# A change to a kernel

A Trainium2 kernel in Tile for eight cores. Each change is traced through the code before it is run; then its result is given, and at the end why.

## The inputs

From the reference program:

~~~python
D_MODEL = 2048
BATCH = 1
SEQ = 512
DEPTH = 1
HEAD_DIM = D_MODEL // 16
N_HEADS_MOBA = 6
N_HEADS_FOX = 6
N_HEADS_MEM = 4
W_MOBA = N_HEADS_MOBA * HEAD_DIM
W_FOX = N_HEADS_FOX * HEAD_DIM
W_MEM = N_HEADS_MEM * HEAD_DIM
MIX_WIDTH = W_MOBA + W_FOX + W_MEM
IN_WIDTH = 4 * W_MOBA + 4 * W_FOX + N_HEADS_FOX + 2 * W_MEM
N_MEM = 256
MOBA_BLOCK = 256
MOBA_TOPK = 3
MOBA_Q_CHUNK = 16
FOX_Q_BLOCK = 128
T5_BUCKETS = 32
T5_MAX_DIST = 128
EPS = 1e-6
NEG = -1e30
kernel_name = "hybrid_moba_fox_memory_parallel_heads"
_drawn_inputs = setup_float32
def setup_float32(seed: int = 0) -> dict:
    key = jax.random.key(0)
    ks = jax.random.split(key, 11)
    f32 = jnp.float32
    x = jax.random.normal(ks[0], (BATCH, SEQ, D_MODEL), f32)
    mem = jax.random.normal(ks[1], (BATCH, N_MEM, D_MODEL), f32)
    w_in = jax.random.normal(ks[2], (DEPTH, D_MODEL, IN_WIDTH), f32) * D_MODEL ** -0.5
    b_forget = 2.0 + 0.5 * jax.random.normal(ks[3], (DEPTH, N_HEADS_FOX), f32)
    w_mem_kv = jax.random.normal(ks[4], (DEPTH, D_MODEL, 2 * W_MEM), f32) * D_MODEL ** -0.5
    w_out = jax.random.normal(ks[5], (DEPTH, MIX_WIDTH, D_MODEL), f32) * MIX_WIDTH ** -0.5
    g_pre = 1.0 + 0.1 * jax.random.normal(ks[6], (DEPTH, D_MODEL), f32)
    g_post = 1.0 + 0.1 * jax.random.normal(ks[7], (DEPTH, D_MODEL), f32)
    g_mem = 1.0 + 0.1 * jax.random.normal(ks[8], (DEPTH, D_MODEL), f32)
    rel_bias = 0.5 * jax.random.normal(ks[9], (N_HEADS_MOBA, T5_BUCKETS), f32)
    return {"x": x, "mem": mem, "w_in": w_in, "b_forget": b_forget, "w_mem_kv": w_mem_kv,
            "w_out": w_out, "g_pre": g_pre, "g_post": g_post, "g_mem": g_mem,
            "rel_bias": rel_bias}
def setup_float32(seed=0):
    import zlib
    import numpy as np
    out = dict(_drawn_inputs(seed))
    spreads = {}
    factors = {'g_mem': 2.897}
    for name, (base, spread) in spreads.items():
        noise = np.random.default_rng([zlib.crc32(name.encode()), seed]).standard_normal(out[name].shape)
        drawn = base * np.exp(spread * noise) if base else spread * noise
        out[name] = jnp.asarray(drawn.astype(out[name].dtype))
    for name, factor in factors.items():
        out[name] = (out[name] * factor).astype(out[name].dtype)
    return out
def setup_inputs():
    return {k: jnp.asarray(v).astype(jnp.bfloat16) for k, v in setup_float32(0).items()}
~~~

## The kernel

This version passes the check below.

~~~python
import math
import numpy as np
import concourse.bass as bass
from concourse import mybir
from concourse.libnrt import PhysicalAddress, get_dma_mask_from_physical, logical_to_physical_core_id
BF16 = mybir.dt.bfloat16
F32 = mybir.dt.float32
ACT = mybir.ActivationFunctionType
ALU = mybir.AluOpType
S, D, DH = 512, 2048, 128
KT = D // 128
NT = S // 128
EPS = 1e-6
BIG = 1e30
SCALE = DH ** -0.5
NKEY = (256, 256, 384, 512)
GROUPS = [list(range(8))]
def input_shard_spec():
    return {}
def _bucket(d):
    n = max(d, 0)
    if n < 16:
        return n
    nf = np.float32(n)
    large = 16 + int(np.float32(np.log(nf / np.float32(16)) / np.float32(math.log(8.0))) * np.float32(16))
    return min(large, 31)
def _constants():
    import ml_dtypes
    bf = ml_dtypes.bfloat16
    ident = np.eye(128, dtype=np.float32)
    tri = np.tril(np.ones((128, 128)))
    maskd = np.where(tri > 0, 0.0, BIG)
    mask = np.zeros((128, 2, 256), np.float32)
    mask[:, 0, :128] = maskd
    mask[:, 0, 128:] = BIG
    mask[:, 1, 128:] = maskd
    selw = np.zeros((128, 136), np.float32)
    selw[np.arange(128), 8 * (np.arange(128) % 16) + 7] = 1.0
    grp = (np.arange(128)[:, None] // 8 == np.arange(128)[None, :] // 8).astype(np.float32) / D
    ncum = np.zeros((128, 256), np.float32)
    ncum[:, :128] = -np.triu(np.ones((128, 128)))
    ncum[:, 128:] = -1.0
    strip = np.zeros((33, 768), np.float32)
    for m in range(768):
        d = 511 - m
        if d < 0:
            strip[32, m] = BIG
        else:
            strip[_bucket(d), m] = -1.0
    fox = np.concatenate([mask.reshape(128, 512), ncum], axis=1).astype(bf)
    return ident.astype(bf), ident[::-1].astype(bf), fox, selw.astype(bf), grp, strip.astype(bf)
def kernel(tc, ins, outs):
    import contextlib
    nc = tc.nc
    out = outs[0]
    x, mem, w_in, w_kv, w_out = ins["x"], ins["mem"], ins["w_in"], ins["w_mem_kv"], ins["w_out"]
    g_pre, g_post, g_mem, rel_bias, b_forget = ins["g_pre"], ins["g_post"], ins["g_mem"], ins["rel_bias"], ins["b_forget"]
    id_np, flip_np, fox_np, sel_np, grp_np, strip_np = _constants()
    id_d = nc.inline_tensor(id_np, name="id_const")
    flip_d = nc.inline_tensor(flip_np, name="flip_const")
    fox_d = nc.inline_tensor(fox_np, name="fox_const")
    sel_d = nc.inline_tensor(sel_np, name="sel_const")
    grp_d = nc.inline_tensor(grp_np, name="grp_const")
    strip_d = nc.inline_tensor(strip_np, name="strip_const")
    strip_scratch = nc.dram_tensor("strip_scratch", [6, 768], BF16)
    with (
        tc.sbuf_pool(name="const", bufs=1) as const,
        tc.sbuf_pool(name="big", bufs=1) as big,
        tc.sbuf_pool(name="work", bufs=2) as work,
        tc.sbuf_pool(name="soft", bufs=4) as soft,
        tc.sbuf_pool(name="stat", bufs=4) as stat,
        tc.psum_pool(name="ps", bufs=1) as psum,
        tc.manual_schedule(),
    ):
        turn = {"t": 0, "S": 0, "P": 0, "o": 0}
        banks = {
            "t": ("t0", "t1"),
            "S": ("s0", "s1", "m0", "t1", "t0", "a2", "s1", "t1"),
            "P": ("t0", "a2", "t1", "m0", "t0", "a2", "t0", "a2"),
            "o": ("t1", "m0", "s0", "a1") + 3 * ("s0", "a1", "a0", "s1"),
        }
        def bank(kind, shape, dtype, name):
            if kind in turn:
                turn[kind] += 1
                kind = banks[kind][(turn[kind] - 1) % len(banks[kind])]
            return psum.tile(shape, dtype, name=name, tag=kind)
        ident_t = const.tile([128, 128], BF16, name="ident")
        ident = ident_t[:]
        relw = const.tile([33, 6], BF16, name="relw")
        strip_c = const.tile([33, 768], BF16, name="strip_c")
        strip_s = const.tile([6, 768], BF16, name="strip_s")
        grow = [const.tile([16, 128], BF16, name=f"grow{i}") for i in range(2)]
        gT = const.tile([128, 32], F32, name="gT")
        warm = const.tile([128, 512], BF16, name="warm")
        ones_b = const.tile([128, 128], BF16, name="ones_b")
        nhalf = const.tile([128, 2], F32, name="nhalf")
        flip_t = const.tile([128, 128], BF16, name="flip")
        flip = flip_t[:]
        fox_t = const.tile([128, 768], BF16, name="fox_c")
        mask = fox_t[:, 0:512].rearrange("p (a n) -> p a n", a=2)
        ncum = fox_t[:, 512:768]
        sel_t = const.tile([128, 136], BF16, name="selw")
        grp_t = const.tile([128, 128], F32, name="grp")
        grpf = grp_t[:]
        junk1 = const.tile([128, 1], F32, name="junk1")
        dum = const.tile([1, 64], BF16, name="dum")
        fz = const.tile([128, 2, NT], F32, name="fz")
        bfg = const.tile([128, 2], BF16, name="bfg")
        gpost = const.tile([128, 256], BF16, name="gpost")
        xres = const.tile([128, NT, 256], BF16, name="xres")
        xh = [[big.tile([128, 2, 1024], BF16, name=f"xh{h}{a}") for a in range(2)] for h in range(2)]
        wqa = big.tile([128, 8, 256], BF16, name="wqa")
        wqb = big.tile([128, 8, 256], BF16, name="wqb")
        wk = big.tile([128, KT, 256], BF16, name="wk")
        wv = big.tile([128, KT, 264], BF16, name="wv")
        wf = big.tile([128, KT, 6], BF16, name="wf")
        wg = big.tile([128, KT, 256], BF16, name="wg")
        wo = big.tile([128, 2, D], BF16, name="wo")
        mn = big.tile([128, 2, D], BF16, name="mn")
        mT = big.tile([128, KT, 256], BF16, name="mT")
        hT = big.tile([128, KT, S], BF16, name="hT")
        half = [hT[:, :, h * 256:(h + 1) * 256] for h in range(2)]
        qT = [big.tile([128, 2, 256], BF16, name=f"qT{h}") for h in range(2)]
        kT = big.tile([128, 2, S], BF16, name="kT")
        vt = [big.tile([128, 256], BF16, name=f"v{t}") for t in range(NT)]
        gate = big.tile([128, 2, S], F32, name="gate")
        yT = [big.tile([128, 2, 128], BF16, name=f"yT{t}") for t in range(NT)]
        nbias = [big.tile([128, 2, NKEY[t]], F32, name=f"nbias{t}") for t in range(NT)]
        recv = [big.tile([128, 8, 256], BF16, name=f"recv{t}") for t in range(2)] + [big.tile([128, D], BF16, name="recv2")]
        mine = big.tile([128, 256], BF16, name="mine")
        recv3 = [big.tile([128, D // 2], BF16, name=f"recv3{i}") for i in range(2)]
        fin = [big.tile([128, 8, 256], BF16, name=f"fin{t}") for t in range(NT)]
        bias_r = big.tile([128, 2, 640], BF16, name="bias_r")
        carry = big.tile([128, 2], F32, name="carry")
        rstd = big.tile([128, NT], F32, name="rstd")
        bc = big.tile([128, S], F32, name="bc")
        def ld(dst, src, **kw):
            nc.sync.dma_start(out=dst, in_=src, **kw)
        def load_x(h, a, engine, w=1024, i=0):
            c = a * 1024 + i * w
            engine.dma_start(out=xh[h][a][:, :, i * w:(i + 1) * w], in_=x[0, h * 256:(h + 1) * 256, c:c + w].rearrange("(t p) d -> p t d", p=128))
        def cols(src, col, n, k0=0, k1=KT):
            return src[0, k0 * 128:k1 * 128, bass.ds(col, n)].rearrange("(k p) c -> p k c", p=128)
        load_x(0, 0, nc.scalar, 512, 0)
        nc.scalar.dma_start(out=grow[0][:], in_=g_pre[0, :].rearrange("(k p) -> k p", p=128))
        nc.scalar.dma_start(out=ident, in_=id_d[:, :])
        load_x(0, 0, nc.scalar, 512, 1)
        load_x(0, 1, nc.scalar, 512, 0)
        nc.vector.memset(warm[:], 0.0)
        nc.vector.memset(relw[:], 1.0)
        nc.gpsimd.dma_start(out=grow[1][:], in_=g_mem[0, :].rearrange("(k p) -> k p", p=128))
        nc.gpsimd.dma_start(out=strip_c[:], in_=strip_d[:, :])
        nc.gpsimd.dma_start(out=relw[0:32, :], in_=rel_bias[:, :].rearrange("o b -> b o"), allow_slow_non_contiguous=True)
        nc.vector.memset(nhalf[:], -0.5)
        nc.vector.memset(ones_b[:], 1.0)
        nc.scalar.activation(out=junk1[:], in_=nhalf[:, 0:1], func=ACT.Exp)
        nc.gpsimd.memset(kT[:, :, 256:], 0.0)
        nc.gpsimd.memset(vt[2][:], 0.0)
        nc.gpsimd.memset(vt[3][:], 0.0)
        pw = bank("m0", [128, 512], F32, "pw")
        for i in range(6):
            nc.tensor.matmul(pw[:], lhsT=warm[:, 0:128], rhs=warm[:], start=True, stop=True)
        pid = nc.partition_id()
        i3 = pid % 3
        m2 = pid % 2
        is_mem = (9 - pid) >> 3
        is_fox = (pid + 3) >> 3
        def within(v, hi):
            return nc.s_assert_within(v, 0, hi, skip_runtime_bounds_check_because="sum of role offsets over the eight core indices")
        qcol = within(i3 * 256 + is_mem * 6150 + is_fox * 3072, 6406)
        gcol = within(i3 * 256 + 2304 + is_mem * 4358 + is_fox * 3072, 6918)
        vcol = within(i3 * 256 + 1536 + is_fox * 3072, 5888)
        kcol = within(i3 * 256 + 768 + is_fox * 3072, 5888)
        orow = within(i3 * 256 + is_mem * 1536 + is_fox * 768, 1792)
        nc.gpsimd.dma_start(out=bfg[:], in_=b_forget[0:1, bass.ds(i3 * 2, 2)].broadcast_to([128, 2]), allow_slow_non_contiguous=True)
        load_x(0, 1, nc.sync, 512, 1)
        ld(wqa[:], cols(w_in, qcol, 256, 0, 8))
        for a in range(2):
            ld(wqb[:, 4 * a:4 * a + 4, :], cols(w_in, qcol, 256, 8 + 4 * a, 12 + 4 * a))
        ld(wf[:], w_in[0, :, 6144:6150].rearrange("(k p) c -> p k c", p=128), allow_slow_non_contiguous=True)
        nc.gpsimd.tensor_copy(wv[:, :, 256:258], wf[:, :, bass.ds(i3 * 2, 2)])
        def gains(i):
            pg0 = bank("m0", [128, 16], BF16, "pg0")
            nc.tensor.transpose(pg0[:], grow[i][:], ident[0:16, 0:16])
            nc.vector.tensor_copy(gT[:, 16 * i:16 * i + 16], pg0[:])
        def strips():
            for c, b in enumerate(("s1", "m0")):
                pstrip = bank(b, [6, 512], F32, "pstrip")
                nc.tensor.matmul(pstrip[:, :384], lhsT=relw[:], rhs=strip_c[:, c * 384:(c + 1) * 384], start=True, stop=True)
                nc.vector.tensor_copy(strip_s[:, c * 384:(c + 1) * 384], pstrip[:, :384])
        def transpose_group(src, dstT, g0, a, kk, b="t", evac=True):
            pt = bank(b, [128, 4, 256], BF16, "pt")
            for i in range(4):
                for t in range(2):
                    nc.tensor.transpose(pt[:, i, t * 128:(t + 1) * 128], src[:, t, (kk + i) * 128:(kk + i + 1) * 128], ident)
            def finish():
                for i in range(4):
                    k = a * 8 + kk + i
                    if kk:
                        nc.scalar.activation(out=dstT[:, k, :], in_=pt[:, i, :], func=ACT.Copy, scale=gT[:, g0 + k:g0 + k + 1])
                    else:
                        nc.vector.tensor_scalar(out=dstT[:, k, :], in0=pt[:, i, :], scalar1=gT[:, g0 + k:g0 + k + 1], scalar2=None, op0=ALU.mult)
            if evac:
                finish()
            return finish
        def transpose_part(src, dstT, g0, a):
            for kk in range(0, 8, 4):
                transpose_group(src, dstT, g0, a, kk)
        def mean_square_part(part, ms, a):
            junk = work.tile([128, 1024], BF16, name="junk", tag="junk", bufs=1)
            nc.scalar.activation(out=junk[:], in_=part[:, 0, :], func=ACT.Square, scale=D ** -0.5, accum_out=ms[:, a, 0:1])
            junk = work.tile([128, 1024], BF16, name="junkv", tag="junkv", bufs=1)
            nc.vector.tensor_tensor_reduce(out=junk[:], in0=part[:, 1, :], in1=part[:, 1, :], scale=1.0 / D, scalar=0.0, op0=ALU.mult, op1=ALU.add, accum_out=ms[:, a, 1:2])
        def make_rstd(ms, out):
            nc.gpsimd.tensor_tensor(out=out, in0=ms[:, 0, :], in1=ms[:, 1, :], op=ALU.add)
            nc.gpsimd.tensor_scalar(out=out, in0=out, scalar1=EPS, scalar2=None, op0=ALU.add)
            nc.gpsimd.tensor_tensor(out=out, in0=out, in1=nhalf[:], op=ALU.pow)
        def split2(src, shape, name):
            hi = stat.tile(shape, BF16, name=f"{name}_hi", tag=f"{name}_hi", bufs=2)
            nc.vector.tensor_copy(hi[:], src)
            lo = stat.tile(shape, BF16, name=f"{name}_lo", tag=f"{name}_lo", bufs=2)
            nc.vector.tensor_tensor(out=lo[:], in0=src, in1=hi[:], op=ALU.subtract)
            return hi, lo
        def make_bc(src, n, dst):
            parts = split2(src, [128, n], f"rs{n}")
            ps = bank("m0", [128, 512], F32, "psbc")
            for t in range(n):
                for i in range(2):
                    nc.tensor.matmul(ps[:, t * 128:(t + 1) * 128], lhsT=parts[i][:, t:t + 1].to_broadcast([128, 128]), rhs=ident, start=i == 0, stop=i == 1, skip_group_check=True)
            nc.scalar.copy(dst, ps[:, :n * 128])
        def wslice(w, k, h):
            if w is None:
                w, k = (wqa, k) if k < 8 else (wqb, k - 8)
            return w[:, k, h * 128:(h + 1) * 128]
        def proj_head(w, src, h, n=256, ps=None, ks=(0, KT)):
            if ps is None:
                ps = bank("a", [128, n], F32, "pproj")
            for k in range(*ks):
                nc.tensor.matmul(ps[:], lhsT=wslice(w, k, h), rhs=src[:, k, :n], start=k == 0, stop=k == KT - 1, skip_group_check=True)
            return ps
        def proj_v(src, ps, n=256):
            for a in range(2):
                for t in range(2):
                    for k in range(8 * a, 8 * a + 8):
                        nc.tensor.matmul(ps[t][:, :n], lhsT=src[:, k, t * 128:(t + 1) * 128], rhs=wv[:, k, 0:n], start=k == 0, stop=k == KT - 1)
        def evac_v(ps, t0, rs, forget=None):
            for t in range(2):
                if forget is not None:
                    nc.vector.scalar_tensor_tensor(out=forget[:, :, t0 + t], in0=ps[t][:, 256:258], scalar=rs[:, t:t + 1], in1=bfg[:], op0=ALU.mult, op1=ALU.add)
                nc.scalar.activation(out=vt[t0 + t][:], in_=ps[t][:, :256], func=ACT.Copy, scale=rs[:, t:t + 1])
        def gate_z(ps, hf, h):
            r = slice(hf * 256, (hf + 1) * 256)
            z = work.tile([128, 256], F32, name="z", tag="z", bufs=4)
            nc.vector.tensor_tensor(out=z[:], in0=ps[:], in1=bc[:, r], op=ALU.mult)
            th = work.tile([128, 256], F32, name="th", tag="th", bufs=4)
            nc.scalar.activation(out=th[:], in_=z[:], func=ACT.Tanh, scale=0.5)
            return lambda: nc.vector.scalar_tensor_tensor(out=gate[:, h, r], in0=th[:], scalar=1.0, in1=z[:], op0=ALU.add, op1=ALU.mult)
        def scores(t):
            n, hf = NKEY[t], t // 2
            ps = []
            for h in range(2):
                s = bank("S", [128, 512], F32, "s")
                q = qT[hf][:, h, (t % 2) * 128:(t % 2 + 1) * 128]
                nc.tensor.matmul(s[:, :n], lhsT=q, rhs=kT[:, h, :n], start=True, stop=True)
                sb = soft.tile([128, 512], F32, name="sb", tag="sb", bufs=2)
                nm = stat.tile([128, 1], F32, name="nm", tag="nm")
                nc.vector.tensor_tensor_reduce(out=sb[:, :n], in0=s[:, :n], in1=nbias[t][:, h, :], scale=1.0, scalar=3.0e38, op0=ALU.add, op1=ALU.min, accum_out=nm[:])
                p = soft.tile([128, 512], BF16, name="p", tag="p", bufs=4)
                sm = stat.tile([128, 1], F32, name="sm", tag="sm")
                nc.scalar.activation(out=p[:, :n], in_=sb[:, :n], func=ACT.Exp, bias=nm[:], scale=-1.0, accum_out=sm[:])
                ps.append((p, sm))
            return ps
        def normalise(t, ps):
            n = NKEY[t]
            rss, res = [], []
            for p, sm in ps:
                rs = stat.tile([128, 1], F32, name="rs", tag="rs")
                nc.vector.reciprocal(rs[:], sm[:])
                rss.append(rs)
            for (p, sm), rs in zip(ps, rss):
                pn = soft.tile([128, 512], BF16, name="pn", tag="pn")
                nc.vector.tensor_scalar(out=pn[:, :n], in0=p[:, :n], scalar1=rs[:], scalar2=None, op0=ALU.mult)
                res.append(pn)
            return res
        def p_transpose(t, pns):
            jn = NKEY[t] // 128
            pT = work.tile([128, 2, 4, 128], BF16, name="pT", tag="pT", bufs=4)
            for h in range(2):
                pt = bank("P", [128, 4, 128], BF16, "ptp")
                for j in range(jn):
                    nc.tensor.transpose(pt[:, j, :], pns[h][:, j * 128:(j + 1) * 128], ident)
                if h:
                    nc.scalar.copy(pT[:, h, :jn, :], pt[:, :jn, :])
                else:
                    nc.vector.tensor_copy(pT[:, h, :jn, :], pt[:, :jn, :])
            return pT
        def values(t, pT, b):
            o = bank(b, [128, 2, 128], F32, "pv")
            jn = NKEY[t] // 128
            for h in range(2):
                for j in range(jn):
                    nc.tensor.matmul(o[:, h, :], lhsT=vt[j][:, h * 128:(h + 1) * 128], rhs=pT[:, h, j, :], start=j == 0, stop=j == jn - 1, skip_group_check=True)
            return lambda: nc.vector.scalar_tensor_tensor(out=yT[t][:], in0=o[:], scalar=0.5, in1=gate[:, :, t * 128:(t + 1) * 128], op0=ALU.mult, op1=ALU.mult)
        def out_part(t, osb, cs, c0=0, by="VAVA"):
            for c in cs:
                ps = bank("o", [128, 512], F32, "po")
                for h in range(2):
                    nc.tensor.matmul(ps[:], lhsT=yT[t][:, h, :], rhs=wo[:, h, c * 512:(c + 1) * 512], start=h == 0, stop=h == 1)
                dst = osb[:, (c - c0) * 512:(c - c0 + 1) * 512]
                if by[c] == "A":
                    nc.scalar.copy(dst, ps[:])
                else:
                    nc.vector.tensor_copy(dst, ps[:])
        def exchange(dst, src, sem, pattern="R (S h) n -> S (R h) n", **sizes):
            inc = cc.remote_dma_broadcast_einops(dst, src, remote_sem=sem, rearrange=pattern, sizes=sizes or None)
            cc.wait_inc(sem, inc, acquire=[dst])
        def out_proj(t, by="VAVA"):
            osb = work.tile([128, D], BF16, name="osb", tag="osb")
            out_part(t, osb, range(4), 0, by)
            if t < 2:
                exchange(recv[t][:], osb[:], cc.sems[t], "R (S h) (c n) -> S (h c) R n", c=8)
            else:
                exchange(recv[t][:], osb[:], cc.sems[t])
        def sum_bank(b):
            return bank(b, [128, 256], F32, "por")
        def sum_rows(t, po, cs=range(8)):
            for c in cs:
                src = recv[t][:, c * 256:(c + 1) * 256] if t < 3 else recv3[c // 4][:, c % 4 * 256:(c % 4 + 1) * 256]
                nc.tensor.matmul(po[:], lhsT=sel_t[:, 7 - c:135 - c], rhs=src, start=c == 0, stop=c == 7)
        def finish_rows(t, dst, po):
            junk = work.tile([128, 256], BF16, name="junk2", tag="junk2", bufs=1)
            ss = stat.tile([128, 1], F32, name="ss2", tag="ss2")
            nc.scalar.activation(out=junk[:], in_=po, func=ACT.Square, accum_out=ss[:])
            og = work.tile([128, 256], F32, name="og", tag="og")
            nc.vector.tensor_tensor(out=og[:], in0=po, in1=gpost[:], op=ALU.mult)
            r2 = stat.tile([128, 1], F32, name="r2", tag="r2")
            def scale(b="t0"):
                pg = bank(b, [128, 1], F32, "pg")
                nc.tensor.matmul(pg[:], lhsT=grpf, rhs=ss[:], start=True, stop=True)
                nc.vector.tensor_scalar(out=r2[:], in0=pg[:], scalar1=EPS, scalar2=None, op0=ALU.add)
                nc.gpsimd.tensor_tensor(out=r2[:], in0=r2[:], in1=nhalf[:, 0:1], op=ALU.pow)
            def finish():
                nc.vector.scalar_tensor_tensor(out=dst, in0=og[:], scalar=r2[:], in1=xres[:, t, :], op0=ALU.mult, op1=ALU.add)
            return scale, finish
        def out_rows(t):
            return out[0, t * 128:(t + 1) * 128, :].rearrange("(r h) (c n) -> (h c) r n", r=8, c=8)
        def share(t):
            inc = cc.remote_dma_broadcast_einops(fin[t][:], mine[:], remote_sem=cc.sems[4 + t], repeat="R p f -> S p R f")
            cc.wait_inc(cc.sems[4 + t], inc, acquire=[fin[t][:]])
        def gather_store(first, ts):
            for arm in tc.SwitchCoreId([mybir.EngineType.Pool, mybir.EngineType.SP], n=512):
                rank = arm.logical % 8
                base = arm.logical - rank
                def mask_to_zero(r):
                    here = logical_to_physical_core_id(base + r, arm.node_id_4, trn_type="TRN2")
                    there = logical_to_physical_core_id(base, arm.node_id_4, trn_type="TRN2")
                    engines = get_dma_mask_from_physical(here, there)
                    while bin(engines).count("1") > 8:
                        engines &= engines - 1
                    return engines, PhysicalAddress.from_phys(there, node_id=arm.node_id_4)
                if rank:
                    dma_mask, pa = mask_to_zero(rank)
                    for t in ts:
                        cc.remote_dma(fin[t][:, rank, :], fin[t][:, 0, :], remote_sem=cc.sems[4 + t], local_sem=cc.sems[8 + t], pid=pa.pnc, routing_id=pa.rid, dma_engine_mask=dma_mask)
                        cc.wait_inc(cc.sems[8 + t], bin(dma_mask).count("1"), acquire_for_writing=[fin[t][:, 0, :]])
                else:
                    total = sum(bin(mask_to_zero(r)[0]).count("1") for r in range(1, 8))
                    if first == 0:
                        nc.sync.dma_start(out=dum[:], in_=recv3[1][0:1, 0:64])
                    for t in range(first, ts[-1] + 1):
                        if t in ts:
                            cc.wait_inc(cc.sems[4 + t], total, acquire=[fin[t][:]])
                        nc.sync.dma_start(out=out_rows(t), in_=fin[t][:])
        def bias_moba(h):
                pb = bank(f"a{h}", [128, 512], F32, "pb")
                nc.tensor.matmul(pb[:], lhsT=flip, rhs=bias_r[:, h, 0:512], start=True, stop=True)
                pb0 = bank(("m0", "t1")[h], [128, 256], F32, "pb0")
                nc.tensor.matmul(pb0[:], lhsT=flip, rhs=bias_r[:, h, 384:640], start=True, stop=True)
                nc.scalar.copy(nbias[0][:, h, :], pb0[:])
                nc.scalar.copy(nbias[1][:, h, :], pb[:, 256:512])
                nc.scalar.copy(nbias[2][:, h, :], pb[:, 128:512])
                nc.vector.tensor_copy(nbias[3][:, h, :], pb[:])
        def bias_mem():
            for t in range(NT):
                nc.gpsimd.memset(nbias[t][:, :, 0:256], 0.0)
                if NKEY[t] > 256:
                    nc.gpsimd.memset(nbias[t][:, :, 256:], BIG)
        def fox_nlf(fz):
            az = stat.tile([128, 2, NT], F32, name="az", tag="az")
            nc.vector.tensor_scalar(out=az[:], in0=fz[:], scalar1=-1.0, scalar2=None, op0=ALU.mult)
            nc.vector.tensor_tensor(out=az[:], in0=az[:], in1=fz[:], op=ALU.max)
            nc.scalar.activation(out=az[:], in_=az[:], func=ACT.Exp, scale=-1.0)
            nc.scalar.activation(out=az[:], in_=az[:], func=ACT.Ln, bias=1.0)
            nlf = stat.tile([128, 2, NT], F32, name="nlf", tag="nlf")
            nc.vector.tensor_scalar(out=nlf[:], in0=fz[:], scalar1=0.0, scalar2=None, op0=ALU.min)
            nc.vector.tensor_tensor(out=nlf[:], in0=az[:], in1=nlf[:], op=ALU.subtract)
            nc.scalar.activation(out=junk1[:], in_=nhalf[:, 0:1], func=ACT.Exp)
            return split2(nlf[:], [128, 2, NT], "nl2")
        def fox_bias(hf, parts):
            psc = bank(("m0", "t1")[hf], [128, 2, 256], F32, "psc")
            for h in range(2):
                for i in range(2):
                    for t in range(2):
                        nc.tensor.matmul(psc[:, h, t * 128:], lhsT=parts[i][:, h, 2 * hf + t:2 * hf + t + 1].to_broadcast([128, 128]), rhs=ncum[:, :256 - 128 * t], start=i == 0 and t == 0, stop=i == 1 and t == 1, skip_group_check=True)
            if hf == 0:
                nc.scalar.copy(nbias[2][:, :, 0:256], psc[:])
                nc.scalar.copy(nbias[3][:, :, 0:256], psc[:])
                nc.vector.tensor_copy(carry[:], psc[:, :, 255])
                for a in range(2):
                    for h in range(2):
                        nc.vector.tensor_tensor(out=nbias[a][:, h, :], in0=psc[:, h, :], in1=mask[:, a, :], op=ALU.add)
            else:
                for h in range(2):
                    nc.vector.scalar_tensor_tensor(out=nbias[2][:, h, 256:384], in0=psc[:, h, 0:128], scalar=carry[:, h:h + 1], in1=mask[:, 0, 0:128], op0=ALU.add, op1=ALU.add)
                    nc.vector.scalar_tensor_tensor(out=nbias[3][:, h, 256:512], in0=psc[:, h, :], scalar=carry[:, h:h + 1], in1=mask[:, 1, :], op0=ALU.add, op1=ALU.add)
        def mean_squares():
            return stat.tile([128, 2, 2], F32, name="msx", tag="msx")
        def scale_q(hf, h, src):
            nc.vector.scalar_tensor_tensor(out=qT[hf][:, h, :], in0=src[:], scalar=-SCALE, in1=bc[:, hf * 256:(hf + 1) * 256], op0=ALU.mult, op1=ALU.mult)
        ms = mean_squares()
        pq = [bank(f"a{i}", [128, 256], F32, "pproj") for i in range(2)]
        f = transpose_group(xh[0][0], half[0], 0, 0, 0, "t0", evac=False)
        gains(0)
        f()
        for i in range(1, 4):
            transpose_group(xh[0][i // 2], half[0], 0, i // 2, 4 * (i % 2), ("t0", "t1", "a2", "s0")[i])
        gains(1)
        for a in range(2):
            mean_square_part(xh[0][a], ms, a)
        for k in range(KT):
            for h in range(2):
                nc.tensor.matmul(pq[h][:], lhsT=wslice(None, k, h), rhs=half[0][:, k, :], start=k == 0, stop=k == KT - 1)
            if k == 7:
                strips()
        make_rstd(ms, rstd[:, 0:2])
        qraw = [work.tile([128, 256], F32, name=f"qraw{h}", tag=f"qraw{h}", bufs=1) for h in range(2)]
        for h in range(2):
            nc.scalar.copy(qraw[h][:], pq[h][:])
        nc.gpsimd.dma_start(out=strip_scratch[:, :], in_=strip_s[:])
        sap = strip_scratch[bass.ds(i3 * 2, 2), :]
        def load_halves(w, src, col):
            for a in range(2):
                ld(w[:, 8 * a:8 * a + 8, 0:256], cols(src, col, 256, 8 * a, 8 * a + 8))
        ld_dummy = [dum[:], id_d[0:1, 0:64]]
        pv01 = [bank(f"s{t}", [128, 512], F32, "pv01") for t in range(2)]
        rstd_m = big.tile([128, 2], F32, name="rstd_m")
        bc_m = big.tile([128, 256], F32, name="bc_m")
        with tc.If(pid >= 2) as c1:
            load_halves(wv, w_in, vcol)
            proj_v(half[0], pv01, 258)
        with c1.Else():
            for t in range(2):
                ld(mn[:, t, :], mem[0, t * 128:(t + 1) * 128, :])
            ms_m = mean_squares()
            for a in range(2):
                transpose_part(mn[:, :, a * 1024:(a + 1) * 1024], mT, 16, a)
                mean_square_part(mn[:, :, a * 1024:(a + 1) * 1024], ms_m, a)
            make_rstd(ms_m, rstd_m[:])
            bias_mem()
        load_x(1, 0, nc.sync)
        load_x(1, 1, nc.sync)
        ld(bias_r[:], bass.AP(tensor=sap.tensor, offset=sap.offset, ap=[[1, 128], [768, 2], [1, 640]]))
        ms = mean_squares()
        turn_x = 0
        for a in range(2):
            mean_square_part(xh[1][a], ms, a)
            for kk in range(0, 8, 4):
                transpose_group(xh[1][a], half[1], 0, a, kk, ("t0", "t1", "a2", "t0")[turn_x])
                turn_x += 1
        make_rstd(ms, rstd[:, 2:4])
        ld(flip, flip_d[:, :])
        ld(fox_t[:], fox_d[:, :])
        pv23 = [bank(f"a{t}", [128, 512], F32, "pv23") for t in range(2)]
        with tc.If(pid >= 2) as c1:
            load_halves(wk, w_in, kcol)
            proj_v(half[1], pv23, 258)
            evac_v(pv01, 0, rstd[:, 0:2], fz)
        with c1.Else():
            load_halves(wv, w_kv, m2 * 256 + 512)
            proj_v(mT, pv23)
        pk = [bank(f"s{h}", [128, S], F32, "pk") for h in range(2)]
        pq1 = bank("a2", [128, 2, 256], F32, "pq1")
        with tc.If(pid >= 2) as c1:
            evac_v(pv23, 2, rstd[:, 2:4], fz)
            for _ in range(2):
                ld(*ld_dummy)
            proj_head(wk, hT, 0, S, pk[0])
            make_bc(rstd[:], NT, bc[:])
            parts = fox_nlf(fz)
            for h in range(2):
                scale_q(0, h, qraw[h])
            proj_head(wk, hT, 1, S, pk[1])
            for h in range(2):
                nc.vector.tensor_tensor(out=kT[:, h, :], in0=pk[h][:], in1=bc[:], op=ALU.mult)
        with c1.Else():
            load_halves(wk, w_kv, m2 * 256)
            evac_v(pv23, 0, rstd_m)
            make_bc(rstd_m[:], 2, bc_m[:])
            for h in range(2):
                proj_head(wk, mT, h, ps=pk[h][:, 0:256])
                nc.vector.tensor_tensor(out=kT[:, h, :256], in0=pk[h][:, :256], in1=bc_m[:], op=ALU.mult)
            make_bc(rstd[:], NT, bc[:])
            for h in range(2):
                scale_q(0, h, qraw[h])
        with tc.If(pid >= 5) as c1:
            for hf in range(2):
                fox_bias(hf, parts)
        with c1.Else():
            with tc.If(pid >= 2):
                for h in range(2):
                    bias_moba(h)
        for h in range(2):
            proj_head(None, half[1], h, ps=pq1[:, h, :])
        ld(wg[:], cols(w_in, gcol, 256))
        ld(wo[:], w_out[0, bass.ds(orow, 256), :].rearrange("(h p) d -> p h d", p=128))
        ld(sel_t[:], sel_d[:, :])
        ld(grpf, grp_d[:, :])
        ld(gpost[:], g_post[0, :].rearrange("(c n) -> c n", c=8).unsqueeze(0).broadcast_to([16, 8, 256]))
        ld(xres[:], x[0, :, :].rearrange("(t r) (c n) -> t (r c) n", t=NT, c=8)[:, bass.ds(pid * 128, 128), :].rearrange("t p n -> p t n"))
        with tc.collective(replica_groups=GROUPS, shared_outs=[r[:] for r in recv + recv3] + [f[:] for f in fin], sems=12) as cc:
            p = [None] * NT
            pT = [None] * NT
            for t in range(2):
                p[t] = scores(t)
            for h in range(2):
                scale_q(1, h, pq1[:, h, :])
            for t in range(2):
                p[t] = normalise(t, p[t])
            def gate_bank(b):
                return bank(b, [128, 256], F32, "pgate")
            mul = [None] * 2
            y = [None] * NT
            g = gate_bank("a0")
            proj_head(wg, half[0], 0, ps=g)
            mul[0] = gate_z(g, 0, 0)
            g = gate_bank("a1")
            proj_head(wg, half[0], 1, ps=g, ks=(0, 12))
            for t in range(2):
                pT[t] = p_transpose(t, p[t])
            proj_head(wg, half[0], 1, ps=g, ks=(12, KT))
            mul[1] = gate_z(g, 0, 1)
            for t in range(2):
                y[t] = values(t, pT[t], ("s0", "s1")[t])
            for f in mul + y[:2]:
                f()
            p[2] = scores(2)
            g = gate_bank("a0")
            proj_head(wg, half[1], 0, ps=g, ks=(0, 10))
            out_proj(0, "VAVA")
            p[2] = normalise(2, p[2])
            p[3] = scores(3)
            proj_head(wg, half[1], 0, ps=g, ks=(10, KT))
            mul[0] = gate_z(g, 1, 0)
            pT[2] = p_transpose(2, p[2])
            g = gate_bank("m0")
            proj_head(wg, half[1], 1, ps=g)
            p[3] = normalise(3, p[3])
            mul[0]()
            acc = [xh[1][t][:].rearrange("p a n -> p (a n)").bitcast(F32) for t in range(2)]
            def add_rows(t, i):
                n = 1024 >> i
                src = acc[t] if i else recv[t][:].rearrange("p r n -> p (r n)")
                nc.vector.tensor_tensor(out=acc[t][:, :n], in0=src[:, :n], in1=src[:, n:2 * n], op=ALU.add)
            add_rows(0, 0)
            mul[1] = gate_z(g, 1, 1)
            osb = work.tile([128, D], BF16, name="osb", tag="osb")
            out_part(1, osb, range(3), 0, "AAAA")
            add_rows(0, 1)
            mul[1]()
            add_rows(0, 2)
            pT[3] = p_transpose(3, p[3])
            scale0, finish0 = finish_rows(0, mine[:], acc[0][:, :256])
            out_part(1, osb, (3,), 0, "AAAA")
            exchange(recv[1][:], osb[:], cc.sems[1], "R (S h) (c n) -> S (h c) R n", c=8)
            y[2] = values(2, pT[2], "t1")
            y[2]()
            y[3] = values(3, pT[3], "m0")
            y[3]()
            scale0()
            finish0()
            share(0)
            out_proj(2, "AAAA")
            for i in range(3):
                add_rows(1, i)
            osb3 = [w[:, 0:4, :].rearrange("p a n -> p (a n)") for w in (wqa, wqb)]
            for i in range(2):
                out_part(3, osb3[i], (2 * i, 2 * i + 1), 2 * i, "AAAA")
                exchange(recv3[i][:], osb3[i], cc.sems[(3, 8)[i]])
            fins = [f[:, 0, :] for f in fin]
            po = [sum_bank(b) for b in ("m0", "s0")]
            scale1, finish1 = finish_rows(1, fins[1], acc[1][:, :256])
            scale1("t0")
            finish1()
            sum_rows(2, po[0])
            scale2, finish2 = finish_rows(2, fins[2], po[0][:])
            gather_store(0, (1,))
            sum_rows(3, po[1], range(4))
            scale2("a2")
            finish2()
            sum_rows(3, po[1], range(4, 8))
            gather_store(2, (2,))
            scale3, finish3 = finish_rows(3, fins[3], po[1][:])
            scale3("t0")
            finish3()
            gather_store(3, (3,))
~~~

## The check

Each version is built for the chip and then run in the instruction-level simulator with its race detector on. The run must end, and the outputs must be finite and agree with the reference within bounds. A version can fail by a data race, a semaphore race, a deadlock, NaN or inf, wrong values, a read of memory that it has not written, or a refusal by the build. The simulator fills memory that was never written with NaN and refuses most reads of bytes that still belong to an earlier tile. Tile gives a tile its slot at its first write; tiles of one tag take their slots in the order in which the code first writes them, while other ready work may be reordered; a deadlock over slots is found when the kernel is built.

## Change 1, to the kernel above

~~~diff
--- before.py
+++ after.py
@@ -108,7 +108,10 @@
         bfg = const.tile([128, 2], BF16, name="bfg")
         gpost = const.tile([128, 256], BF16, name="gpost")
         xres = const.tile([128, NT, 256], BF16, name="xres")
-        xh = [[big.tile([128, 2, 1024], BF16, name=f"xh{h}{a}") for a in range(2)] for h in range(2)]
+        xh = [big.tile([128, 2, 1024], BF16, name=f"xh{a}") for a in range(2)]
+        xs = const.tile([128, 512], BF16, name="xs")
+        gB = const.tile([128, 512], BF16, name="gB")
+        hs = const.tile([128, 514], BF16, name="hs")
         wqa = big.tile([128, 8, 256], BF16, name="wqa")
         wqb = big.tile([128, 8, 256], BF16, name="wqb")
         wk = big.tile([128, KT, 256], BF16, name="wk")
@@ -118,8 +121,15 @@
         wo = big.tile([128, 2, D], BF16, name="wo")
         mn = big.tile([128, 2, D], BF16, name="mn")
         mT = big.tile([128, KT, 256], BF16, name="mT")
-        hT = big.tile([128, KT, S], BF16, name="hT")
-        half = [hT[:, :, h * 256:(h + 1) * 256] for h in range(2)]
+        hT = big.tile([128, 16, 514], BF16, name="hT")
+        def hcols(k, a=0, b=S):
+            c = slice(k % 4 * 128, k % 4 * 128 + 128)
+            if b - a == 128:
+                return hT[:, a // 32 + k // 4, c]
+            return hT[:].rearrange("p (t q) n -> p t q n", q=4)[:, a // 128:b // 128, k // 4, c]
+        def mcols(k, a=0, b=256):
+            return mT[:, k, a:b]
+        half = [lambda k, a=0, b=256: hcols(k, a, b), lambda k, a=0, b=256: hcols(k, 256 + a, 256 + b)]
         qT = [big.tile([128, 2, 256], BF16, name=f"qT{h}") for h in range(2)]
         kT = big.tile([128, 2, S], BF16, name="kT")
         vt = [big.tile([128, 256], BF16, name=f"v{t}") for t in range(NT)]
@@ -136,16 +146,16 @@
         bc = big.tile([128, S], F32, name="bc")
         def ld(dst, src, **kw):
             nc.sync.dma_start(out=dst, in_=src, **kw)
-        def load_x(h, a, engine, w=1024, i=0):
+        def load_x(a, engine, w=1024, i=0):
             c = a * 1024 + i * w
-            engine.dma_start(out=xh[h][a][:, :, i * w:(i + 1) * w], in_=x[0, h * 256:(h + 1) * 256, c:c + w].rearrange("(t p) d -> p t d", p=128))
+            engine.dma_start(out=xh[a][:, :, i * w:(i + 1) * w], in_=x[0, 0:256, c:c + w].rearrange("(t p) d -> p t d", p=128))
         def cols(src, col, n, k0=0, k1=KT):
             return src[0, k0 * 128:k1 * 128, bass.ds(col, n)].rearrange("(k p) c -> p k c", p=128)
-        load_x(0, 0, nc.scalar, 512, 0)
+        load_x(0, nc.scalar, 512, 0)
         nc.scalar.dma_start(out=grow[0][:], in_=g_pre[0, :].rearrange("(k p) -> k p", p=128))
         nc.scalar.dma_start(out=ident, in_=id_d[:, :])
-        load_x(0, 0, nc.scalar, 512, 1)
-        load_x(0, 1, nc.scalar, 512, 0)
+        load_x(0, nc.scalar, 512, 1)
+        load_x(1, nc.scalar, 512, 0)
         nc.vector.memset(warm[:], 0.0)
         nc.vector.memset(relw[:], 1.0)
         nc.gpsimd.dma_start(out=grow[1][:], in_=g_mem[0, :].rearrange("(k p) -> k p", p=128))
@@ -173,8 +183,12 @@
         kcol = within(i3 * 256 + 768 + is_fox * 3072, 5888)
         orow = within(i3 * 256 + is_mem * 1536 + is_fox * 768, 1792)
         nc.gpsimd.dma_start(out=bfg[:], in_=b_forget[0:1, bass.ds(i3 * 2, 2)].broadcast_to([128, 2]), allow_slow_non_contiguous=True)
-        load_x(0, 1, nc.sync, 512, 1)
+        load_x(1, nc.sync, 512, 1)
         ld(wqa[:], cols(w_in, qcol, 256, 0, 8))
+        xrow = within((pid >> 2) * 128 + 256, 384)
+        xcol = within((pid % 4) * 512, 1536)
+        ld(xs[:], x[0, bass.ds(xrow, 128), bass.ds(xcol, 512)])
+        nc.gpsimd.dma_start(out=gB[:], in_=g_pre[0:1, bass.ds(xcol, 512)].broadcast_to([128, 512]))
         for a in range(2):
             ld(wqb[:, 4 * a:4 * a + 4, :], cols(w_in, qcol, 256, 8 + 4 * a, 12 + 4 * a))
         ld(wf[:], w_in[0, :, 6144:6150].rearrange("(k p) c -> p k c", p=128), allow_slow_non_contiguous=True)
@@ -196,10 +210,14 @@
             def finish():
                 for i in range(4):
                     k = a * 8 + kk + i
+                    dst = dstT(k)
+                    src = pt[:, i, :]
+                    if len(dst.shape) == 3:
+                        src = src.rearrange("p (b r) -> p b r", r=128)
                     if kk:
-                        nc.scalar.activation(out=dstT[:, k, :], in_=pt[:, i, :], func=ACT.Copy, scale=gT[:, g0 + k:g0 + k + 1])
+                        nc.scalar.activation(out=dst, in_=src, func=ACT.Copy, scale=gT[:, g0 + k:g0 + k + 1])
                     else:
-                        nc.vector.tensor_scalar(out=dstT[:, k, :], in0=pt[:, i, :], scalar1=gT[:, g0 + k:g0 + k + 1], scalar2=None, op0=ALU.mult)
+                        nc.vector.tensor_scalar(out=dst, in0=src, scalar1=gT[:, g0 + k:g0 + k + 1], scalar2=None, op0=ALU.mult)
             if evac:
                 finish()
             return finish
@@ -236,13 +254,13 @@
             if ps is None:
                 ps = bank("a", [128, n], F32, "pproj")
             for k in range(*ks):
-                nc.tensor.matmul(ps[:], lhsT=wslice(w, k, h), rhs=src[:, k, :n], start=k == 0, stop=k == KT - 1, skip_group_check=True)
+                nc.tensor.matmul(ps[:], lhsT=wslice(w, k, h), rhs=src(k, 0, n), start=k == 0, stop=k == KT - 1, skip_group_check=True)
             return ps
         def proj_v(src, ps, n=256):
             for a in range(2):
                 for t in range(2):
                     for k in range(8 * a, 8 * a + 8):
-                        nc.tensor.matmul(ps[t][:, :n], lhsT=src[:, k, t * 128:(t + 1) * 128], rhs=wv[:, k, 0:n], start=k == 0, stop=k == KT - 1)
+                        nc.tensor.matmul(ps[t][:, :n], lhsT=src(k, t * 128, (t + 1) * 128), rhs=wv[:, k, 0:n], start=k == 0, stop=k == KT - 1)
         def evac_v(ps, t0, rs, forget=None):
             for t in range(2):
                 if forget is not None:
@@ -419,19 +437,32 @@
             nc.vector.scalar_tensor_tensor(out=qT[hf][:, h, :], in0=src[:], scalar=-SCALE, in1=bc[:, hf * 256:(hf + 1) * 256], op0=ALU.mult, op1=ALU.mult)
         ms = mean_squares()
         pq = [bank(f"a{i}", [128, 256], F32, "pproj") for i in range(2)]
-        f = transpose_group(xh[0][0], half[0], 0, 0, 0, "t0", evac=False)
+        f = transpose_group(xh[0], half[0], 0, 0, 0, "t0", evac=False)
         gains(0)
         f()
         for i in range(1, 4):
-            transpose_group(xh[0][i // 2], half[0], 0, i // 2, 4 * (i % 2), ("t0", "t1", "a2", "s0")[i])
+            transpose_group(xh[i // 2], half[0], 0, i // 2, 4 * (i % 2), ("t0", "t1", "a2", "s0")[i])
         gains(1)
         for a in range(2):
-            mean_square_part(xh[0][a], ms, a)
+            mean_square_part(xh[a], ms, a)
+        junk = work.tile([128, 512], BF16, name="junkx", tag="junkv", bufs=1)
+        nc.vector.tensor_tensor_reduce(out=junk[:], in0=xs[:], in1=xs[:], scale=1.0 / D, scalar=0.0, op0=ALU.mult, op1=ALU.add, accum_out=hs[:, 512:514].bitcast(F32))
+        nc.vector.tensor_tensor(out=xs[:], in0=xs[:], in1=gB[:], op=ALU.mult)
+        def own_rows():
+            px = bank("t0", [128, 4, 128], BF16, "pxt")
+            for j in range(4):
+                nc.tensor.transpose(px[:, j, :], xs[:, j * 128:(j + 1) * 128], ident)
+            nc.vector.tensor_copy(hs[:, 0:512], px[:].rearrange("p j r -> p (j r)"))
+            with tc.collective(replica_groups=GROUPS, shared_outs=[hT[:]], sems=1, stream="rows") as ag:
+                inc = ag.remote_dma_broadcast_einops(hT[:, 8:16, :], hs[:], remote_sem=ag.sems[0], repeat="R p n -> S p R n")
+                ag.wait_inc(ag.sems[0], inc, acquire=[hT[:, 8:16, :]])
         for k in range(KT):
             for h in range(2):
-                nc.tensor.matmul(pq[h][:], lhsT=wslice(None, k, h), rhs=half[0][:, k, :], start=k == 0, stop=k == KT - 1)
+                nc.tensor.matmul(pq[h][:], lhsT=wslice(None, k, h), rhs=half[0](k), start=k == 0, stop=k == KT - 1)
             if k == 7:
                 strips()
+            if k == 11:
+                own_rows()
         make_rstd(ms, rstd[:, 0:2])
         qraw = [work.tile([128, 256], F32, name=f"qraw{h}", tag=f"qraw{h}", bufs=1) for h in range(2)]
         for h in range(2):
@@ -453,21 +484,15 @@
                 ld(mn[:, t, :], mem[0, t * 128:(t + 1) * 128, :])
             ms_m = mean_squares()
             for a in range(2):
-                transpose_part(mn[:, :, a * 1024:(a + 1) * 1024], mT, 16, a)
+                transpose_part(mn[:, :, a * 1024:(a + 1) * 1024], mcols, 16, a)
                 mean_square_part(mn[:, :, a * 1024:(a + 1) * 1024], ms_m, a)
             make_rstd(ms_m, rstd_m[:])
             bias_mem()
-        load_x(1, 0, nc.sync)
-        load_x(1, 1, nc.sync)
         ld(bias_r[:], bass.AP(tensor=sap.tensor, offset=sap.offset, ap=[[1, 128], [768, 2], [1, 640]]))
-        ms = mean_squares()
-        turn_x = 0
-        for a in range(2):
-            mean_square_part(xh[1][a], ms, a)
-            for kk in range(0, 8, 4):
-                transpose_group(xh[1][a], half[1], 0, a, kk, ("t0", "t1", "a2", "t0")[turn_x])
-                turn_x += 1
-        make_rstd(ms, rstd[:, 2:4])
+        ssq = hT[:, 8:16, 512:514].bitcast(F32).rearrange("p (t q) o -> p t (q o)", q=4)
+        nc.vector.tensor_reduce(out=rstd[:, 2:4], in_=ssq, axis=mybir.AxisListType.X, op=ALU.add)
+        nc.gpsimd.tensor_scalar(out=rstd[:, 2:4], in0=rstd[:, 2:4], scalar1=EPS, scalar2=None, op0=ALU.add)
+        nc.gpsimd.tensor_tensor(out=rstd[:, 2:4], in0=rstd[:, 2:4], in1=nhalf[:], op=ALU.pow)
         ld(flip, flip_d[:, :])
         ld(fox_t[:], fox_d[:, :])
         pv23 = [bank(f"a{t}", [128, 512], F32, "pv23") for t in range(2)]
@@ -477,19 +502,19 @@
             evac_v(pv01, 0, rstd[:, 0:2], fz)
         with c1.Else():
             load_halves(wv, w_kv, m2 * 256 + 512)
-            proj_v(mT, pv23)
+            proj_v(mcols, pv23)
         pk = [bank(f"s{h}", [128, S], F32, "pk") for h in range(2)]
         pq1 = bank("a2", [128, 2, 256], F32, "pq1")
         with tc.If(pid >= 2) as c1:
             evac_v(pv23, 2, rstd[:, 2:4], fz)
             for _ in range(2):
                 ld(*ld_dummy)
-            proj_head(wk, hT, 0, S, pk[0])
+            proj_head(wk, hcols, 0, S, pk[0])
             make_bc(rstd[:], NT, bc[:])
             parts = fox_nlf(fz)
             for h in range(2):
                 scale_q(0, h, qraw[h])
-            proj_head(wk, hT, 1, S, pk[1])
+            proj_head(wk, hcols, 1, S, pk[1])
             for h in range(2):
                 nc.vector.tensor_tensor(out=kT[:, h, :], in0=pk[h][:], in1=bc[:], op=ALU.mult)
         with c1.Else():
@@ -497,7 +522,7 @@
             evac_v(pv23, 0, rstd_m)
             make_bc(rstd_m[:], 2, bc_m[:])
             for h in range(2):
-                proj_head(wk, mT, h, ps=pk[h][:, 0:256])
+                proj_head(wk, mcols, h, ps=pk[h][:, 0:256])
                 nc.vector.tensor_tensor(out=kT[:, h, :256], in0=pk[h][:, :256], in1=bc_m[:], op=ALU.mult)
             make_bc(rstd[:], NT, bc[:])
             for h in range(2):
@@ -556,7 +581,7 @@
             proj_head(wg, half[1], 1, ps=g)
             p[3] = normalise(3, p[3])
             mul[0]()
-            acc = [xh[1][t][:].rearrange("p a n -> p (a n)").bitcast(F32) for t in range(2)]
+            acc = [xh[t][:].rearrange("p a n -> p (a n)").bitcast(F32) for t in range(2)]
             def add_rows(t, i):
                 n = 1024 >> i
                 src = acc[t] if i else recv[t][:].rearrange("p r n -> p (r n)")
~~~

### Trace

1. The diff, hunk by hunk.
   - `xh` becomes two tiles. `xs`, `gB` [128,512] and `hs` [128,514] are new.
   - `hT` becomes [128,16,514], read through `hcols`. `mcols` wraps `mT`, and `half` holds lambdas.
   - `load_x` loses its `h` argument and covers rows 0..255 only.
   - `xrow`/`xcol` loads of `xs` and `gB` are added.
   - `transpose_group`, `proj_head` and `proj_v` call their source or destination as a function.
   - `own_rows` uses bank t0 and a collective with one semaphore, stream "rows".
   - The load, squares, transposes and `make_rstd` of rows 256..511 go. A `tensor_reduce` over `ssq` replaces them.
   - `acc` now aliases `xh[t]`.

2. Does `hcols` address one layout in both of its forms? Row tile t, feature group q = k//4 is index 4t+q, and column block k%4.
   - 128-wide form, a=0, k=0: index 0, columns 0:128. a=128, k=15: 4+3=7, columns 384:512. a=384, k=5: 12+1=13, columns 128:256.
   - Wide form, a=256, b=512, k=5: t slice 2:4, q=1, so indices 9 and 13.
   - a=0, b=512: four tiles at q, 4+q, 8+q, 12+q.
   
   Both forms agree, and no slice reaches columns 512:514.

3. Does the exchange land where `hcols` reads? Core r loads rows 256+(r>>2)*128 and features (r%4)*512, and its block goes to `hT[:, 8:16, :]` at slot R=r.
   - Core 0: index 8, t=2, q=0.
   - Core 5: index 13, rows 384..511, features 512..1023, so t=3, q=1.
   - Core 7: index 15, t=3, q=3.
   
   Inside a block, `px[:, j, :]` is the transpose of `xs[:, j*128:(j+1)*128]`, so hs columns j*128.. hold feature chunk 4q+j by row. That is k=4q+j. The largest row start is 384 and the largest column 1536; both bounds hold.

4. Are the gains and squares right? The `tensor_tensor_reduce` reads raw `xs` first, and the multiply by `gB` then overwrites it. Both are Vector instructions on the same tile, and Tile adds the waits for that overlap. `gB` holds `g_pre` at the same `xcol`, broadcast to all partitions. The old path multiplied bf16 x by a float32 copy of the bf16 gain and rounded once to bf16; the new product also rounds once, and the transpose then moves the value unchanged. Values match.

5. The sums. `hs[:, 512:514].bitcast(F32)` is one float32 per partition, where the partition is the row. Byte 1024 in `hs` and 1028*i+1024 in `hT` are multiples of 4, which satisfies the element alignment that the Trainium skill's SBUF page states. `ssq` is [128,8,1], viewed as [128,2,4]. The reduction over the last axis gives [128,2]: four feature groups for tile 2, four for tile 3. With 1/D already applied, EPS and the power -0.5 complete rstd. Partition p holds row p of the tile, as `make_bc` and `evac_v` expect.

6. Is every byte written before it is read? `hs` 0:512 comes from the copy and 512:514 from the accumulator, so all 514 columns are filled before the send. `hT[:, 0:8, 0:512]` comes from the four transpose groups (k 0..15). `hT[:, 8:16, :]` comes from eight senders. Columns 512:514 of slots 0..7 stay unwritten, and `ssq` takes only `8:16`. No unwritten read appears.

7. Can a peer's write meet a local access? Before the collective no line touches `hT[:, 8:16]`. `shared_outs=[hT[:]]` covers slots 0..7 too, which the matmuls for k=12..15 still read. The only remote destination is `hT[:, 8:16, :]`, so those reads share no bytes with it. The later readers (`ssq`, `proj_v(half[1], ...)`, `proj_head`) follow `ag.wait_inc(..., acquire=[hT[:, 8:16, :]])`.

8. Could the eight cores block one another? `own_rows` sits outside every `tc.If`, so all eight enter it. A send needs `xs`, `gB`, the px copy and the peers' readiness; none of these needs received rows. There is no cycle. The implementation behind `stream="rows"` is not printed.

9. Semaphore reuse: `ag.sems[0]` is waited for the full `inc`, so no increment of that exchange remains afterwards. The 12 semaphores of `cc` belong to a later context.

10. PSUM. px is 1 KiB in t0. The earlier t0 tile was evacuated by `f()`, and px is read by the one copy. The pq groups stay open in a0 and a1 while px is transposed in t0, so the transpose's clearing of a bank's bits cannot reach them. The removed groups used t0, t1, a2, t0 by explicit name, so the `turn` counters are unchanged. `pq1` takes a2 after the remaining a2 group, evacuated long before.

11. Operand shapes. Evacuation rearranges pt[:, i, :] to [128,2,128] to match dst. The matmul takes rhs [128,2,128] or [128,4,128] with a flat output of 256 or 512 columns. The element count and order agree, and steps beyond dim 0 lie along the partition, which the SBUF page of the Trainium skill allows. Whether the builder demands equal ranks is not printed. Stationary slices and `proj_v` stay two-dimensional.

12. Removed and reused buffers. `xh[0]` and `xh[1]` are last read by the first-half transposes and squares; `acc` writes them after the first exchange, and 2×1024 bf16 is 1024 float32, as `add_rows` needs. `junkx` shares tag junkv after the two junkv writes on the same engine. Space falls: 8 KiB of `xh` leaves and about 3.1 KiB arrives.

13. Weighing. No fault follows from the printed lines. The riskiest new access is the read of `hT[:, 8:16]`, closed by `ag.wait_inc(ag.sems[0], inc, acquire=[hT[:, 8:16, :]])`. The residual doubt is the builder's view of the three-dimensional moving operand and of the second collective stream. The forecast is that the version will pass.

Verdict before the run: it passes the check (chance of passing: 77 in 100).

### Result

The version produced NaN or inf.

~~~text
concourse.bass_interp.WorkerFailure: Worker process crashed during simulation: 2 (exit code 1), 8 (exit code 1)
Worker 2 raised bass_rust.NonfiniteError: hs_138 has 1 nan elements, 0.0015199416342412452%
(The other workers' errors are in this exception's `raised`, and on stderr.)
~~~

## Trying a fix

Worker 2 names `hs_138` with 1 NaN element, 0.00152%; 128 x 514 = 65,792 elements, and 1/65,792 is that share, so all of `hs` is likely checked as bf16, as the send of `hs[:]` reads it. Worker 8 also crashed, but its error is not printed. Columns 512:514 hold a float32 sum, written through `accum_out=hs[:, 512:514].bitcast(F32)`. Its low half is arbitrary mantissa bits; where eight particular bits are ones and the other mantissa bits are not all zero, that half reads as a bf16 NaN although the sum is finite. Trace step 5 checked alignment, not this. A repair has to carry the sum in values finite as bf16: a rounded high part and a residual. That cures sender and receiver alike. `ssq` has the same punning and changes too; `acc` is used only as float32 while aliased.

~~~diff
--- before.py
+++ after.py
@@ -447,5 +447,8 @@
             mean_square_part(xh[a], ms, a)
         junk = work.tile([128, 512], BF16, name="junkx", tag="junkv", bufs=1)
-        nc.vector.tensor_tensor_reduce(out=junk[:], in0=xs[:], in1=xs[:], scale=1.0 / D, scalar=0.0, op0=ALU.mult, op1=ALU.add, accum_out=hs[:, 512:514].bitcast(F32))
+        xsq = stat.tile([128, 1], F32, name="xsq", tag="xsq", bufs=1)
+        nc.vector.tensor_tensor_reduce(out=junk[:], in0=xs[:], in1=xs[:], scale=1.0 / D, scalar=0.0, op0=ALU.mult, op1=ALU.add, accum_out=xsq[:])
+        nc.vector.tensor_copy(hs[:, 512:513], xsq[:])
+        nc.vector.tensor_tensor(out=hs[:, 513:514], in0=xsq[:], in1=hs[:, 512:513], op=ALU.subtract)
         nc.vector.tensor_tensor(out=xs[:], in0=xs[:], in1=gB[:], op=ALU.mult)
         def own_rows():
@@ -490,6 +493,7 @@
             bias_mem()
         ld(bias_r[:], bass.AP(tensor=sap.tensor, offset=sap.offset, ap=[[1, 128], [768, 2], [1, 640]]))
-        ssq = hT[:, 8:16, 512:514].bitcast(F32).rearrange("p (t q) o -> p t (q o)", q=4)
-        nc.vector.tensor_reduce(out=rstd[:, 2:4], in_=ssq, axis=mybir.AxisListType.X, op=ALU.add)
+        ssq = stat.tile([128, 8], F32, name="ssq", tag="ssq", bufs=1)
+        nc.vector.tensor_tensor(out=ssq[:], in0=hT[:, 8:16, 512], in1=hT[:, 8:16, 513], op=ALU.add)
+        nc.vector.tensor_reduce(out=rstd[:, 2:4], in_=ssq[:].rearrange("p (t q) -> p t q", q=4), axis=mybir.AxisListType.X, op=ALU.add)
         nc.gpsimd.tensor_scalar(out=rstd[:, 2:4], in0=rstd[:, 2:4], scalar1=EPS, scalar2=None, op0=ALU.add)
         nc.gpsimd.tensor_tensor(out=rstd[:, 2:4], in0=rstd[:, 2:4], in1=nhalf[:], op=ALU.pow)
~~~

Both extra columns now hold finite bf16 numbers, and the receiver adds them in float32 with a relative error near 2^-17, far below the bf16 rounding elsewhere. The two tiles add tens of bytes per partition, and the message size, slots and semaphore count stay the same. What remains is what the early crash hid: the arrival of the second collective stream and the later three-dimensional operands. Neither shows a fault in the printed lines. Chance of passing: 83 in 100.

The patched version passed the check.

The run confirms that the message no longer appears once the sum travels as two bf16 values; the patched version was not run on a chip. The patch removes the NaN pattern and keeps the exchange, giving up the sum's exact float32 bits. It only quiets the simulator's check: the unpatched sum was already a finite float32 at both ends. "A repair has to carry the sum in values finite as bf16" is too strict, since a sum kept in a float32 tile and sent apart from `hs` would have no bf16 halves. The attempt's "the other mantissa bits are not all zero" is inexact: the low seven bits must not all be zero, and the float32's upper mantissa bits do not matter. The `ssq` hunk was not tested alone.

## Why change 1 failed

The message points to the rule: the simulator judges bytes by the type of the access that reads them, here bf16, even where the float32 they form is finite. That the send's read of `hs[:]` raised the error is likely. A low half is NaN for 254 of 65,536 patterns, about 0.5 expected in a core's 128 rows, so only some workers fail. Before the change, the squares stayed in float32 `ms` and no bf16 tile carried them.

On a chip the copy would move the bytes unchanged and `ssq` would read them back as float32, so only the checker objects.

The trace in hindsight. Step 5 stopped short: what it states is true, but it tested `hs[:, 512:514].bitcast(F32)` for alignment ("multiples of 4") and for the later sum, and assumed that a float32 may cross a bf16 tile unseen. Step 6's "all 514 columns are filled before the send" establishes that they are written, not that each half is a finite bf16. No step asked which type the send reads.

The code showed it: `hs` is declared BF16, and the send names `hs[:]` with no bitcast, while both ends that handle the sum use F32. The code also had a bf16-safe pattern in `split2`.

Step 12 met the same kind of alias in `acc` and noted only the order of the accesses and the size. What likely protected that one is that every printed access after its float32 writes goes through the F32 view.

Step 13 drew the false conclusion: "No fault follows from the printed lines" overlooked the send of `hs[:]`, and the access it called riskiest, the read of `hT[:, 8:16]`, did not raise the error. Its residual doubt, the three-dimensional moving operand and the second stream, did not cause this failure. The patched version keeps both.

To carry over. When a change packs a float32 into a bf16 tile by bitcast, check every later access that covers those bytes as bf16, including a whole-tile send: the low half can be a NaN pattern to this simulator even when the number is finite.
